# A change to a kernel

A Trainium2 kernel in Tile. Each change is traced through the code before it is run; then its result is given, and at the end why.

## The inputs

From the reference program:

~~~python
D_MODEL = 1024
BATCH = 1
SEQ = 1024
DEPTH = 1
HEAD_DIM = 64
A_Q_HEADS = 8
A_KV_HEADS = 2
B_HEADS = 8
D_MIX = (A_Q_HEADS + B_HEADS) * HEAD_DIM
A_Q_W = A_Q_HEADS * HEAD_DIM
A_KV_W = A_KV_HEADS * HEAD_DIM
B_W = B_HEADS * HEAD_DIM
D_IN = A_Q_W + 2 * A_KV_W + 3 * B_W
WINDOW = 128
BLOCK = 128
ROT_DIMS = HEAD_DIM // 4
ROPE_THETA = 500000.0
GRID_W = 64
NA_ROWS_MAX = 8
NA_COLS = 16
N_EXPERTS = 32
TOP_K = 4
D_FF = 1024
SWIGLU_LIMIT = 7.0
SWIGLU_ALPHA = 1.702
MOE_BLOCK = 128
EPS = 1e-5
NEG = -1e30
kernel_name = "hybrid_swa_natten_moe_adaln"
_first_inputs = setup_inputs
_narrow_inputs = setup_inputs
_drawn_inputs = setup_inputs
def setup_inputs(seed: int = 0) -> dict:
    key = jax.random.key(seed)
    ks = jax.random.split(key, 20)
    f32 = jnp.float32
    nrm = lambda k, shape, sc: jax.random.normal(k, shape, f32) * sc
    return {
        "x": nrm(ks[0], (BATCH, SEQ, D_MODEL), 1.0),
        "c": nrm(ks[1], (BATCH, D_MODEL), 1.0),
        "w_ada": nrm(ks[2], (DEPTH, D_MODEL, 6 * D_MODEL), D_MODEL ** -0.5),
        "b_ada": nrm(ks[3], (DEPTH, 6 * D_MODEL), 0.02),
        "w_in": nrm(ks[4], (DEPTH, D_MODEL, D_IN), D_MODEL ** -0.5),
        "sink": nrm(ks[5], (DEPTH, A_Q_HEADS), 1.0),
        "rpb": nrm(ks[6], (DEPTH, B_HEADS, 2 * NA_ROWS_MAX - 1, 2 * NA_COLS - 1), 0.5),
        "g_out_a": 1.0 + nrm(ks[7], (DEPTH, A_Q_W), 0.02),
        "g_out_b": 1.0 + nrm(ks[8], (DEPTH, B_W), 0.02),
        "w_out": nrm(ks[9], (DEPTH, D_MIX, D_MODEL), D_MIX ** -0.5),
        "w_router": nrm(ks[10], (DEPTH, D_MODEL, N_EXPERTS), D_MODEL ** -0.5),
        "b_router": nrm(ks[11], (DEPTH, N_EXPERTS), 0.01),
        "w_gate_up": nrm(ks[12], (DEPTH, N_EXPERTS, D_MODEL, 2 * D_FF), D_MODEL ** -0.5),
        "b_gate_up": nrm(ks[13], (DEPTH, N_EXPERTS, 2 * D_FF), 0.01),
        "w_down": nrm(ks[14], (DEPTH, N_EXPERTS, D_FF, D_MODEL), D_FF ** -0.5),
        "b_down": nrm(ks[15], (DEPTH, N_EXPERTS, D_MODEL), 0.01),
        "g_final": 1.0 + nrm(ks[16], (D_MODEL,), 0.02),
    }
def setup_inputs(seed=0):
    import zlib
    import numpy as np
    out = dict(_first_inputs(seed))
    spreads = {}
    factors = {}
    for name, (base, spread) in spreads.items():
        noise = np.random.default_rng([zlib.crc32(name.encode()), seed]).standard_normal(out[name].shape)
        drawn = base * np.exp(spread * noise) if base else spread * noise
        out[name] = __import__('jax').numpy.asarray(drawn.astype(out[name].dtype))
    for name, factor in factors.items():
        out[name] = (out[name] * factor).astype(out[name].dtype)
    return out
def setup_inputs(seed=0):
    out = dict(_narrow_inputs(seed))
    wider = {'sink': 6.69,
     'g_out_a': 3.14,
     'g_out_b': 3.15,
     'b_gate_up': 12.0,
     'b_down': 12.0,
     'g_final': 3.26}
    for name, times in wider.items():
        mean = out[name].mean()
        out[name] = (mean + times * (out[name] - mean)).astype(out[name].dtype)
    return out
def setup_inputs(seed=0):
    import zlib
    import numpy as np
    out = dict(_drawn_inputs(seed))
    spreads = {}
    factors = {}
    for name, (base, spread) in spreads.items():
        noise = np.random.default_rng([zlib.crc32(name.encode()), seed]).standard_normal(out[name].shape)
        drawn = base * np.exp(spread * noise) if base else spread * noise
        out[name] = __import__('jax').numpy.asarray(drawn.astype(out[name].dtype))
    for name, factor in factors.items():
        out[name] = (out[name] * factor).astype(out[name].dtype)
    return out
~~~

## The kernel

This version passes the check below. Parts that the changes do not touch are left out, as marked.

~~~python
import numpy as np
import concourse.bass as bass
from concourse import mybir
F32 = mybir.dt.float32
F32R = mybir.dt.float32r
I32 = mybir.dt.int32
U32 = mybir.dt.uint32
AF = mybir.ActivationFunctionType
ALU = mybir.AluOpType
AX = mybir.AxisListType
PSUM = bass.MemoryType.PSUM
DRAM = bass.MemoryType.DRAM
D = 1024
S = 1024
NT = 8
KD = 8
E = 32
FF = 1024
EPS = 1e-5
NEG = -1e30
# ... lines 21 to 29 stand in the diff
    pos = np.arange(S, dtype=np.float32)
    inv = (np.float32(500000.0) ** (-np.arange(0, 16, 2, dtype=np.float32) / np.float32(16.0))).astype(np.float32)
    ang = (pos[:, None] * inv[None, :]).astype(np.float32)
    cos, sin = np.cos(ang).astype(np.float32), np.sin(ang).astype(np.float32)
    rope = np.concatenate([cos, cos, -sin, sin], axis=1).astype(np.float32)
    c["rope"] = np.ascontiguousarray(rope.reshape(NT, 128, 32).transpose(1, 0, 2))
    qi = np.arange(128)[:, None]
    kj = np.arange(384)[None, :]
    c["mask_a"] = np.where(np.abs(kj - 128 - qi) <= 128, 0.0, NEG).astype(np.float32)
    col = np.arange(64)
    cs = np.clip(col - 8, 0, 48)
    ok = (col[None, :] >= cs[:, None]) & (col[None, :] < cs[:, None] + 16)
    mc = np.where(ok, 0.0, NEG).astype(np.float32)
    c["mask_c"] = np.concatenate([mc, mc], axis=0)
    m9 = np.zeros((128, 9, 64), np.float32)
    m9[:64, 8] = NEG
    m9[64:, 0] = NEG
    c["mask_i"] = m9
    c["lower"] = (np.arange(128)[:, None] < np.arange(128)[None, :]).astype(np.float32)
    c["iota_e"] = np.tile(np.arange(32, dtype=np.float32), (128, 1))
    c["iota_p"] = np.arange(128, dtype=np.float32)[:, None].copy()
# ... lines 51 to 57 stand in the diff
    def __init__(self, tc, nc, args, dbg=None):
        self.tc, self.nc = tc, nc
# ... lines 60 to 65 stand in the diff
        mm(ps, ll, rh, start=False, stop=False)
        mm(ps, lh, rl, start=False, stop=stop)
    def split(self, hi, lo, src, eng_lo=None):
        nc = self.nc
        nc.scalar.activation(hi, src, AF.Copy)
        (eng_lo or nc.vector).tensor_tensor(lo, src, hi.bitcast(F32), op=ALU.subtract)
    def run(self):
        tc, nc = self.tc, self.nc
        with tc.tile_pool(name="dr", bufs=1, space=DRAM) as dr, tc.tile_pool(name="cp", bufs=1) as cp:
            self.d_q = dr.tile([512, S], F32, name="d_q")
            self.d_k = dr.tile([512, S], F32, name="d_k")
            self.d_v = dr.tile([S, 512], F32, name="d_v")
            self.d_b = dr.tile([120, 64 * 128], F32, name="d_b")
# ... lines 79 to 85 stand in the diff
            nc.sync.dma_start(self.idt, self.ident)
            self.eps = cp.tile([128, 1], F32, name="eps")
            nc.vector.memset(self.eps, EPS)
            self.ones = cp.tile([128, 128], F32, name="ones")
            nc.vector.memset(self.ones, 1.0)
            self.ord_i = cp.tile([1, 32], I32, name="ord_i")
            self.n_i = cp.tile([1, 1], I32, name="n_i")
            ap = tc.alloc_tile_pool(name="ap", bufs=1, side="right")
            self.oA = [ap.tile([128, S], F32, name=f"oA{k}") for k in range(4)]
            self.proj_and_a()
            with tc.tile_pool(name="op", bufs=1, reuse_waits="tile") as op:
                self.oh = op.tile([128, KD, S], F32R, name="oh")
                self.ol = op.tile([128, KD, S], F32R, name="ol")
                self.sq = op.tile([128, 2, S], F32, name="sq")
                self.attention_b(op)
                ap.release()
                if self.dbg.get("stop") != "pre":
                    self.out_proj()
            if self.dbg.get("stop") == "pre":
# ... lines 105 to 108 left out
    def proj_and_a(self):
        tc, nc = self.tc, self.nc
        V, A, P, T = nc.vector, nc.scalar, nc.gpsimd, nc.tensor
        with (
            tc.tile_pool(name="hp", bufs=1) as hp,
            tc.tile_pool(name="ps", bufs=2, space=PSUM) as ps,
        ):
            self.ps = ps
            hh = hp.tile([128, KD, S], F32R, name="hh")
            hl = hp.tile([128, KD, S], F32R, name="hl")
# ... lines 119 to 121 left out
            with tc.tile_pool(name="xp", bufs=1) as xp:
# ... lines 123 to 126 left out
                xt = []
                for i in range(NT):
                    t = xp.tile([128, D], F32, name="xt", bufs=8)
# ... lines 130 to 150 left out
                acc = xp.tile([128, 2048], F32, name="acc")
# ... lines 152 to 164 left out
                for half in range(2):
                    for k in range(KD):
                        pt = ps.tile([128, 512], F32, name="pt")
# ... lines 168 to 175 left out
            with tc.tile_pool(name="pp", bufs=1) as pp:
# ... lines 177 to 186 left out
                kh = pp.tile([128, 2, S], F32R, name="kh")
# ... lines 188 to 192 left out
                wh, wl = self.w_chunk(512)
                for i in range(NT):
# ... lines 195 to 202 left out
                    pt = ps.tile([128, 512], F32, name="pt")
# ... lines 204 to 209 left out
                for g in range(2):
                    wh, wl = self.w_chunk(256 * g)
# ... lines 212 to 214 left out
                for n in range(2):
                    wh, wl = self.w_chunk(1792 + 256 * n)
                    for i in range(NT):
                        p = ps.tile([128, 512], F32, name="pm")
                        self.t_form(p[:, :256], i, wh, wl, slice(0, 256))
                        st = pp.tile([128, 512], F32, name="st", bufs=3)
                        A.activation(st[:, :256], p[:, :256], AF.Copy)
                        nc.sync.dma_start(self.d_v[i * 128:(i + 1) * 128, n * 256:(n + 1) * 256], st[:, :256])
                for n in range(2):
                    for d, c0, sc in ((self.d_q, 768, 0.125), (self.d_k, 1280, 1.0)):
                        wh, wl = self.w_chunk(c0 + 256 * n)
                        for f in range(2):
                            for t in range(2):
                                p = ps.tile([128, 512], F32, name="pm")
                                fs, ts = slice(f * 128, f * 128 + 128), slice(t * 512, t * 512 + 512)
                                for k in range(KD):
                                    self.mm3(p, wh[:, k, fs], wl[:, k, fs], hh[:, k, ts], hl[:, k, ts], k == 0, k == 7)
                                st = pp.tile([128, 512], F32, name="st", bufs=3)
# ... lines 233 to 235 left out
    def w_chunk(self, c0):
        nc, pp = self.nc, self.pp
        lo = pp.tile([128, KD, 256], F32R, name="wlo", bufs=2)
        hi = pp.tile([128, KD, 256], F32R, name="whi", bufs=2)
        for kk in range(2):
            ks = slice(4 * kk, 4 * kk + 4)
            raw = pp.tile([128, 4, 256], F32, name="wraw", bufs=2)
# ... lines 243 to 250 left out
    def rope_op(self, t, i):
        P = self.nc.gpsimd
# ... lines 253 to 260 left out
    def q_tile(self, i, wh, wl):
# ... lines 262 to 267 left out
        pt = ps.tile([128, 512], F32, name="pt")
# ... lines 269 to 273 left out
        for u in range(2):
            src = ptv[64 * u:64 * u + 64]
# ... lines 276 to 278 left out
    def att_a(self, i, g, q):
        nc, pp, ps = self.nc, self.pp, self.ps
        V, A, T = nc.vector, nc.scalar, nc.tensor
        kh, kl, vh, vl = self.kA
# ... lines 283 to 307 left out
        for n in range(nk):
            pt = ps.tile([128, 512], F32, name="pt")
# ... lines 310 to 317 left out
        ts = slice(i * 128, (i + 1) * 128)
# ... lines 319 to 321 left out
    def ada_rest(self, ccol):
        nc, pp, ps = self.nc, self.pp, self.ps
        V = nc.vector
        brow = pp.tile([1, 1024], F32, name="brow", bufs=1)
        for n in range(4):
            c0 = 2048 + 1024 * n
            acc = pp.tile([128, 1024], F32, name="aacc", bufs=1)
# ... lines 329 to 362 left out
    def attention_b(self, op):
        tc, nc = self.tc, self.nc
        V, A, P, T = nc.vector, nc.scalar, nc.gpsimd, nc.tensor
        with (
            tc.tile_pool(name="bp", bufs=2, reuse_waits="tile") as bp,
            tc.tile_pool(name="pb", bufs=2, space=PSUM) as pb,
        ):
# ... lines 370 to 377 left out
            pt = pb.tile([128, 512], F32, name="ptb")
# ... lines 379 to 384 left out
            for i in range(NT):
                raw = bp.tile([128, 512], F32, name="vBr")
                nc.sync.dma_start(raw, self.d_v[i * 128:(i + 1) * 128, :])
                self.split(vh[:, i, :], vl[:, i, :], raw, P)
            for h in range(8):
                te = bp.tile([128, 14, 64], F32, name="te")
                for u in range(2):
                    src = bass.AP(tensor=self.d_b.tensor, offset=self.d_b.offset + (h * 15 + 1 - u) * 8192 + 63,
# ... lines 393 to 407 left out
                kh = bp.tile([128, S], F32R, name="kBh")
                kl = bp.tile([128, S], F32R, name="kBl")
                self.split(kh, kl, kr)
                for i in range(NT):
                    if i < 2:
                        k0, w, b = 0, 512, te[:, 6 - 2 * i:14 - 2 * i, :]
                    elif i < 6:
                        k0, w, b = 128 * (i - 2), 576, ti
                    else:
                        s0 = 2 if i == 6 else 0
                        k0, w, b = 512, 512, te[:, s0:s0 + 8, :]
# ... lines 419 to 421 left out
    def att_b(self, bp, pb, h, i, q, kh, kl, vh, vl, k0, w, bias, o2):
        nc = self.nc
        V, A, T = nc.vector, nc.scalar, nc.tensor
        ts = slice(i * 128, (i + 1) * 128)
# ... lines 426 to 441 left out
        pt = pb.tile([128, 512], F32, name="ptb")
# ... lines 443 to 447 left out
        if nk == 5:
            pt = pb.tile([128, 512], F32, name="ptb")
# ... lines 450 to 458 left out
        A.activation(o2[64 * u:64 * u + 64, ts], o[:64, 0:128], AF.Copy)
    def out_proj(self):
        tc, nc = self.tc, self.nc
        V, A, P, T = nc.vector, nc.scalar, nc.gpsimd, nc.tensor
        idt, ones = self.idt, self.ones
        with (
            tc.tile_pool(name="qp", bufs=1, reuse_waits="tile") as qp,
            tc.tile_pool(name="pq", bufs=1, space=PSUM) as pq,
        ):
            bc = {}
            for n, nm in enumerate(("gate_m", "shift_f", "scale_f")):
                bc[nm] = qp.tile([128, D], F32, name=nm)
                nc.sync.dma_start(bc[nm], self.d_mod[0:1, 1024 * n:1024 * n + 1024].to_broadcast([128, 1024]))
            V.tensor_scalar(bc["scale_f"], bc["scale_f"], 1.0, None, op0=ALU.add)
            wr = qp.tile([128, KD, 32], F32, name="wr")
# ... lines 474 to 476 left out
            bd = qp.tile([32, D], F32, name="bd")
            nc.sync.dma_start(bd, self.b_down[0])
            lo32 = qp.tile([128, 128], F32, name="lo32")
            nc.sync.dma_start(lo32, self.lower)
            ie = qp.tile([128, 32], F32, name="ie")
            nc.sync.dma_start(ie, self.iota_e)
            ip = qp.tile([128, 1], F32, name="ip")
            nc.sync.dma_start(ip, self.iota_p)
            cap = qp.tile([128, 32], F32, name="cap")
            nc.sync.dma_start(cap, self.caps)
# ... lines 487 to 495 stand in the diff
                raw = qp.tile([128, D], F32, name="wor", bufs=2)
                nc.sync.dma_start(raw, self.w_out[0, k * 128:(k + 1) * 128, :])
                self.split(wh[:, k, :], wl[:, k, :], raw, P if k % 2 else V)
            sqr = qp.tile([128, 2, NT], F32, name="sqr")
            ps2 = pq.tile([128, 512], F32, name="pt", bufs=2)
            psv = ps2[:, 0:32].rearrange("p (a i t) -> p a i t", a=2, t=2)
            for a in range(2):
                for i in range(NT):
                    T.matmul(psv[:, a, i, :], self.sq[:, a, i * 128:(i + 1) * 128], ones[:, 0:2], start=True, stop=True)
            A.activation(sqr, psv[:, :, :, 0], AF.Sqrt, bias=self.eps, scale=1.0 / 512)
# ... lines 506 to 508 left out
            for i in range(NT):
                ts = slice(i * 128, (i + 1) * 128)
                xt = qp.tile([128, D], F32, name="xt", bufs=2)
                nc.sync.dma_start(xt, self.x[0, ts, :])
                ya = qp.tile([128, D], F32, name="ya", bufs=2)
                for m in range(2):
                    cs = slice(512 * m, 512 * m + 512)
                    pp = [pq.tile([128, 512], F32, name="pab", bufs=4) for _ in range(2)]
                    for a in range(2):
                        for k in range(4):
                            self.mm3(pp[a], self.oh[:, 4 * a + k, ts], self.ol[:, 4 * a + k, ts], wh[:, 4 * a + k, cs], wl[:, 4 * a + k, cs],
                                     k == 0, k == 3)
                    A.activation(ya[:, cs], pp[0], AF.Copy, scale=sqr[:, 0, i:i + 1])
                    V.scalar_tensor_tensor(ya[:, cs], pp[1], sqr[:, 1, i:i + 1], ya[:, cs], op0=ALU.mult, op1=ALU.add)
                P.tensor_tensor(ya, ya, bc["gate_m"], op=ALU.mult)
# ... lines 524 to 532 left out
                ht = qp.tile([128, KD, 128], F32, name="ht", bufs=2)
                for m in range(2):
                    pt = pq.tile([128, 512], F32, name="pt", bufs=2)
# ... lines 536 to 546 left out
    def route(self, qp, pr, i, macc, lo32, ie, ip, bd, pq):
        nc = self.nc
        V, A, P, T = nc.vector, nc.scalar, nc.gpsimd, nc.tensor
# ... lines 550 to 568 left out
        V.tensor_reduce(mk, oh.rearrange("p j e -> p e j"), axis=AX.X, op=ALU.add)
# ... lines 570 to 572 left out
        V.tensor_tensor(rk, oh, pr[:, None, 192:224].to_broadcast([128, 4, 32]), op=ALU.mult)
        V.tensor_reduce(w[:, 4, :], rk, axis=AX.X, op=ALU.add)
        pi = qp.tile([128, 4], I32, name="pi", bufs=2)
        V.scalar_tensor_tensor(pi, ixf, float(PITCH), w[:, 4, :], op0=ALU.mult, op1=ALU.add)
        V.tensor_tensor(macc, macc, mk, op=ALU.add)
        pair = qp.tile([128, 4, 2], I32, name="pair", bufs=2)
        V.tensor_scalar(pair[:, :, 0], ip.to_broadcast([128, 4]), float(128 * i), None, op0=ALU.add)
        V.tensor_copy(pair.bitcast(F32)[:, :, 1], gt)
        for j in range(4):
            s = nc.gpsimd.indirect_dma_start(out=self.d_l, out_offset=bass.IndirectOffsetOnAxis(ap=pi[:, j:j + 1], axis=0),
                                             in_=pair[:, j, :], in_offset=None)
            for o in self.scat:
                self.tc.declare_no_dep(s.ins, o.ins, reason="other rows of the lists")
            self.scat.append(s)
        V.tensor_tensor(oh, oh, gt[:, :, None].to_broadcast([128, 4, 32]), op=ALU.mult)
        gd = qp.tile([128, 32], F32, name="gd", bufs=2)
        V.tensor_reduce(gd, oh.rearrange("p j e -> p e j"), axis=AX.X, op=ALU.add)
        T.transpose(pr[:32, 256:384], gd, self.idt)
        gT = qp.tile([32, 128], F32, name="gT", bufs=2)
        V.tensor_copy(gT, pr[:32, 256:384])
        yi = qp.tile([128, D], F32, name="yi", bufs=2)
        for m in range(2):
# ... lines 595 to 601 stand in the diff
        pc = pq.tile([128, 512], F32, name="pr", bufs=2)
        T.matmul(pc[:, 0:32], self.ones, macc, start=True, stop=True)
        T.matmul(pc[:32, 32:34], macc, self.ones[:, 0:2], start=True, stop=True)
        w = qp.tile([128, 12, 32], F32, name="rw")
        col = qp.tile([32, 4], F32, name="rcol")
        V.tensor_scalar(w[:, 0, :], ie, -1.0, 31.0, op0=ALU.mult, op1=ALU.add)
        V.scalar_tensor_tensor(w[:32, 1, :], pc[:32, 0:32], 32.0, w[:32, 0, :], op0=ALU.mult, op1=ALU.add)
        V.tensor_scalar(col[:, 0:1], ip[:32], -1.0, 31.0, op0=ALU.mult, op1=ALU.add)
        V.scalar_tensor_tensor(col[:, 1:2], pc[:32, 32:33], 32.0, col[:, 0:1], op0=ALU.mult, op1=ALU.add)
        V.tensor_scalar(w[:32, 2, :], w[:32, 1, :], col[:, 1:2], None, op0=ALU.is_gt)
        V.tensor_reduce(col[:, 2:3], w[:32, 2, :], axis=AX.X, op=ALU.add)
        V.tensor_scalar(w[:32, 3, :], ie[:32], col[:, 2:3], None, op0=ALU.is_equal)
        V.tensor_copy(col[:, 3:4], pc[:32, 32:33])
        T.matmul(pc[:, 64:96], ip[:32].to_broadcast([32, 128]), w[:32, 3, :], start=True, stop=True)
        V.tensor_copy(self.ord_i, pc[0:1, 64:96])
        T.matmul(pc[:, 96:128], col[:, 3:4].to_broadcast([32, 128]), w[:32, 3, :], start=True, stop=True)
# ... lines 618 to 621 left out
        V.tensor_tensor(w[:, 6, :], cnt, cap, op=ALU.subtract)
        th = qp.tile([128, 8], F32, name="thr")
        V.tensor_scalar(th, ie[:, 0:8], 128.0, None, op0=ALU.mult)
        g8 = qp.tile([128, 32, 8], F32, name="g8")
        V.tensor_tensor(g8, w[:, 6, :, None].to_broadcast([128, 32, 8]), th[:, None, :].to_broadcast([128, 32, 8]),
                        op=ALU.is_gt)
        nb = w[:, 7, :]
        V.tensor_reduce(nb, g8, axis=AX.X, op=ALU.add)
        V.tensor_reduce(th[:, 0:1], nb, axis=AX.X, op=ALU.add)
        V.tensor_copy(self.n_i, th[0:1, 0:1])
        T.transpose(pc[:32, 128:256], nb, self.idt)
# ... lines 633 to 637 left out
        st = w[:, 8, :]
        V.tensor_copy(st, pc[:, 256:288])
        V.tensor_tensor(w[:, 9, :], st, nb, op=ALU.add)
        V.tensor_scalar(w[:, 9, :], w[:, 9, :], ip, None, op0=ALU.is_gt)
        V.tensor_scalar(w[:, 10, :], st, ip, None, op0=ALU.is_le)
        V.tensor_tensor(w[:, 9, :], w[:, 9, :], w[:, 10, :], op=ALU.mult)
        it = qp.tile([128, 2], F32, name="itf")
        V.tensor_tensor(w[:, 10, :], w[:, 9, :], order, op=ALU.mult)
        V.tensor_reduce(it[:, 0:1], w[:, 10, :], axis=AX.X, op=ALU.add)
        V.tensor_scalar(w[:, 11, :], st, ip, None, op0=ALU.subtract)
        V.scalar_tensor_tensor(w[:, 11, :], w[:, 11, :], -128.0, cap, op0=ALU.mult, op1=ALU.add)
        V.tensor_tensor(w[:, 11, :], w[:, 11, :], w[:, 9, :], op=ALU.mult)
        V.tensor_reduce(it[:, 1:2], w[:, 11, :], axis=AX.X, op=ALU.add)
# ... lines 651 to 695 stand in the diff
                n, kind, c, kh = seq[m]
                e = reg(n)
                t = wp.tile([128, 4, 512], F32, name="wr", bufs=RAW)
                rows = slice(512 * kh, 512 * kh + 512)
                if kind == "g":
                    w = self.w_gate_up[0]
                    for u in range(2):
                        nc.sync.dma_start(
                            t[:, :, 256 * u:256 * u + 256],
                            w[bass.ds(e, 1), rows, 1024 * u + 256 * c:1024 * u + 256 * c + 256]
                            .rearrange("a (k p) n -> p (a k) n", p=128))
                else:
                    w = self.w_down[0]
                    nc.sync.dma_start(t, w[bass.ds(e, 1), rows, 512 * c:512 * c + 512]
# ... lines 710 to 812 stand in the diff
        with (
            tc.tile_pool(name="rp", bufs=1) as rp,
            tc.tile_pool(name="pr", bufs=1, space=PSUM) as pr,
        ):
            end = nc.values_load(self.n_i[0:1, 0:1], min_val=0, max_val=MAXITEMS)
            with tc.For_i(0, end, 1) as i:
                it = rp.tile([1, 2], I32, name="it")
                nc.sync.dma_start(it, self.d_it[bass.ds(i, 1), :])
                e = nc.sync.value_load(it[0:1, 0:1], min_val=0, max_val=E - 1)
                off = nc.sync.value_load(it[0:1, 1:2], min_val=0, max_val=PITCH - 128)
                ls = rp.tile([128, 2], I32, name="ls")
                lv = self.d_l.rearrange("(e s) t -> e s t", e=E)
                nc.sync.dma_start(ls, lv[bass.ds(e, 1), bass.ds(off, 128), :].rearrange("a s t -> (a s) t"))
                bias = rp.tile([128, 2048], F32, name="bias")
                nc.sync.dma_start(bias[0:1, :], self.b_gate_up[0][bass.ds(e, 1), :])
                P.partition_broadcast(bias, bias[0:1, :])
                x = rp.tile([128, D], F32, name="x")
                P.indirect_dma_start(out=x, out_offset=None, in_=self.d_h2,
                                     in_offset=bass.IndirectOffsetOnAxis(ap=ls[:, 0:1], axis=0))
                h = rp.tile([128, FF], F32, name="h")
                def transposed(src):
                    t = rp.tile([128, KD, 128], F32, name="t", bufs=2)
                    for m in range(2):
                        pt = pr.tile([128, 512], F32, name="pt", bufs=2)
                        for k in range(4):
                            T.transpose(pt[:, k * 128:(k + 1) * 128], src[:, (4 * m + k) * 128:(4 * m + k + 1) * 128],
                                        self.idt)
                        V.tensor_copy(t[:, 4 * m:4 * m + 4, :], pt.rearrange("p (k t) -> p k t", k=4))
                    return t
                xt = transposed(x)
                for f in range(4):
                    w = rp.tile([128, KD, 512], F32, name="w", bufs=2)
                    for u in range(2):
                        c0 = 1024 * u + 256 * f
                        nc.sync.dma_start(w[:, :, 256 * u:256 * u + 256],
                                          self.w_gate_up[0][bass.ds(e, 1), :, c0:c0 + 256]
                                          .rearrange("a (k p) n -> p (a k) n", p=128))
                    p = pr.tile([128, 512], F32, name="p", bufs=2)
                    for k in range(KD):
                        T.matmul(p, xt[:, k, :], w[:, k, :], start=k == 0, stop=k == KD - 1)
                    g = rp.tile([128, 512], F32, name="g", bufs=2)
                    V.tensor_tensor(g.rearrange("p (u n) -> p u n", u=2), p.rearrange("p (u n) -> p u n", u=2),
                                    bias.rearrange("p (u n) -> p u n", u=2)[:, :, 256 * f:256 * f + 256], op=ALU.add)
# ... lines 856 to 858 left out
                    A.activation(sg, g[:, 0:256], AF.Sigmoid, scale=ALPHA)
                    V.tensor_tensor(sg, sg, g[:, 0:256], op=ALU.mult)
                    V.scalar_tensor_tensor(h[:, 256 * f:256 * f + 256], g[:, 256:512], 1.0, sg, op0=ALU.add, op1=ALU.mult)
                ht = transposed(h)
                y = rp.tile([128, D], F32, name="y")
                for c in range(2):
                    w = rp.tile([128, KD, 512], F32, name="w", bufs=2)
                    nc.sync.dma_start(w, self.w_down[0][bass.ds(e, 1), :, 512 * c:512 * c + 512]
                                      .rearrange("a (k p) n -> p (a k) n", p=128))
                    p = pr.tile([128, 512], F32, name="p", bufs=2)
# ... lines 869 to 876 stand in the diff
        with tc.tile_pool(name="fp", bufs=1, reuse_waits="tile") as fp:
            gf = fp.tile([128, D], F32, name="gf")
            nc.sync.dma_start(gf, self.d_mod[0:1, 3072:4096].to_broadcast([128, 1024]))
            gn = fp.tile([128, D], F32, name="gn")
            nc.sync.dma_start(gn, self.g_final.to_broadcast([128, 1024]))
            for i in range(NT):
                ts = slice(i * 128, (i + 1) * 128)
# ... lines 884 to 890 stand in the diff
                A.activation(y, x2, AF.Square, accum_out=ss[:, 0:1])
                A.activation(ss[:, 1:2], ss[:, 0:1], AF.Sqrt, bias=self.eps, scale=1.0 / D)
                V.reciprocal(ss[:, 1:2], ss[:, 1:2])
                V.scalar_tensor_tensor(y, x2, ss[:, 1:2], gn, op0=ALU.mult, op1=ALU.mult)
                nc.sync.dma_start(self.out[0, ts, :], y)
_INS = ['x', 'c', 'w_ada', 'b_ada', 'w_in', 'sink', 'rpb', 'g_out_a', 'g_out_b', 'w_out', 'w_router', 'b_router',
        'w_gate_up', 'b_gate_up', 'w_down', 'b_down', 'g_final']
def kernel(**inputs):
    import concourse.bacc as bacc
# ... lines 900 to 903 left out
    for name in _INS:
        a = np.ascontiguousarray(inputs[name])
# ... lines 906 to 908 left out
    for name, a in arrays.items():
        args[name[3:]] = nc.dram_tensor(name, a.shape, mybir.dt.from_np(a.dtype), kind="ExternalInput").ap()
    args["out"] = nc.dram_tensor("out", (1, S, D), F32, kind="ExternalOutput").ap()
# ... lines 912 to 915 left out
~~~

## The check

Each version is built for the chip and then run in the instruction-level simulator with its race detector on. The run must end, and the outputs must be finite and agree with the reference within bounds. A version can fail by a data race, a semaphore race, a deadlock, NaN or inf, wrong values, a read of memory that it has not written, or a refusal by the build. The simulator fills memory that was never written with NaN and refuses most reads of bytes that still belong to an earlier tile. Tile gives a tile its slot at its first write; tiles of one tag take their slots in the order in which the code first writes them, while other ready work may be reordered; a deadlock over slots is found when the kernel is built.

## Change 1, to the kernel above

~~~diff
--- before.py
+++ after.py
@@ -21,9 +21,44 @@
 LIM = 7.0
 ALPHA = 1.702
 PITCH = 1152
-ROWS = 1152
+ROWS = S + PITCH
 MAXITEMS = 64
-PLAN = [640, 512, 512, 384, 384] + [256] * 5 + [128] * 22
+PLAN = [576, 512, 448, 320, 320, 256, 256, 256, 192, 192] + [128] * 8 + [64] * 14
+def visits():
+    v = []
+    for r, cap in enumerate(PLAN):
+        off = 0
+        while off < cap:
+            end = min(cap, off + 512)
+            blocks = []
+            while off < end:
+                n = 128 if end - off >= 128 else 64
+                blocks.append((off, n))
+                off += n
+            v.append(("H" if len(blocks) > 1 else "L", r, blocks))
+    return v
+def merged(vis):
+    cost = lambda n: sum(2.75 if b[1] == 128 else 1.85 for b in vis[n][2])
+    streams = []
+    for st in "HL":
+        q = []
+        for n, v in enumerate(vis):
+            if v[0] == st:
+                q += [(n, "g", f, kh) for f in range(4) for kh in range(2)]
+                q += [(n, "d", c, kh) for c, kh in
+                      ([(0, 0), (0, 1), (1, 0), (1, 1)] if st == "H" else [(0, 0), (1, 0), (0, 1), (1, 1)])]
+        streams.append(q)
+    hq, lq = streams
+    out, pe = [], 0.0
+    rate = (len(hq) + len(lq)) / sum(cost(p[0]) for p in hq + lq)
+    i = j = 0
+    while i < len(hq) or j < len(lq):
+        heavy = j >= len(lq) or (i < len(hq) and len(out) >= pe * rate)
+        p = hq[i] if heavy else lq[j]
+        i, j = i + heavy, j + (not heavy)
+        out.append(p)
+        pe += cost(p[0])
+    return out
 def constants():
     c = {}
     c["ident"] = np.eye(128, dtype=np.float32)
@@ -51,7 +86,7 @@
     caps = np.array(PLAN, np.float32)
     c["caps"] = np.tile(caps, (128, 1)).astype(np.float32)
     dummy = np.zeros((E * PITCH, 2), np.int32)
-    dummy[:, 0] = S + np.arange(E * PITCH) % 128
+    dummy[:, 0] = S + np.arange(E * PITCH) % PITCH
     c["lst0"] = dummy
     return c
 class Kernel:
@@ -60,6 +95,7 @@
         self.dbg = dbg or {}
         self.__dict__.update(args)
         self.scat = []
+        self.added = [[], []]
     def mm3(self, ps, lh, ll, rh, rl, start, stop):
         mm = self.nc.tensor.matmul
         mm(ps, lh, rh, start=start, stop=False)
@@ -79,7 +115,7 @@
             self.d_mod = dr.tile([1, 4096], F32, name="d_mod")
             self.d_x2 = dr.tile([S, D], F32, name="d_x2")
             self.d_h2 = dr.tile([ROWS, D], F32, name="d_h2")
-            self.d_y = dr.tile([ROWS, D], F32, name="d_y")
+            self.d_y = [dr.tile([ROWS, 512], F32, name=f"d_y{c}") for c in range(2)]
             self.d_l = dr.tile([E * PITCH, 2], I32, name="d_l")
             self.d_it = dr.tile([128, 2], I32, name="d_it")
             self.idt = cp.tile([128, 128], F32, name="idt")
@@ -487,9 +523,13 @@
             nc.sync.dma_start(self.d_l, self.lst0)
             zero = qp.tile([128, 128], F32, name="zero")
             P.memset(zero, 0.0)
-            for d in (self.d_h2, self.d_y):
-                nc.sync.dma_start(d[S:ROWS].rearrange("p (a b) -> p a b", b=128),
-                                  zero[:, None, :].to_broadcast([128, 8, 128]))
+            for d in (self.d_h2, *self.d_y):
+                for r in range(S, ROWS, 128):
+                    n = d.shape[1] // 128
+                    w = nc.sync.dma_start(d[r:r + 128].rearrange("p (a b) -> p a b", b=128),
+                                          zero[:, None, :].to_broadcast([128, n, 128]))
+                    if d is not self.d_h2:
+                        self.added[d is self.d_y[1]].append(w)
             wl = qp.tile([128, KD, D], F32R, name="wol")
             wh = qp.tile([128, KD, D], F32R, name="woh")
             for k in range(KD):
@@ -595,7 +635,8 @@
             pb = pq.tile([128, 512], F32, name="pab", bufs=4)
             T.matmul(pb, gT, bd[:, 512 * m:512 * m + 512], start=True, stop=True)
             A.activation(yi[:, 512 * m:512 * m + 512], pb, AF.Copy)
-        nc.sync.dma_start(self.d_y[i * 128:(i + 1) * 128, :], yi)
+            self.added[m].append(
+                nc.sync.dma_start(self.d_y[m][i * 128:(i + 1) * 128, :], yi[:, 512 * m:512 * m + 512]))
     def rank(self, qp, pq, macc, ie, ip, cap):
         nc = self.nc
         V, A, P, T = nc.vector, nc.scalar, nc.gpsimd, nc.tensor
@@ -651,45 +692,27 @@
         iti = qp.tile([128, 2], I32, name="iti")
         V.tensor_copy(iti, it)
         nc.sync.dma_start(self.d_it, iti)
-    def visits(self):
-        v = []
-        for r, cap in enumerate(PLAN):
-            off = 0
-            while off < cap:
-                blocks = []
-                while off < cap and len(blocks) < 3:
-                    blocks.append((off, 128))
-                    off += 128
-                v.append((r, blocks))
-        heavy = [u for u in v if len(u[1]) > 1]
-        light = [u for u in v if len(u[1]) == 1]
-        out = []
-        for n, u in enumerate(heavy):
-            out.append(u)
-            a, b = n * len(light) // len(heavy), (n + 1) * len(light) // len(heavy)
-            out += light[a:b]
-        return out
     def experts(self):
         tc, nc = self.tc, self.nc
         V, A, P, T = nc.vector, nc.scalar, nc.gpsimd, nc.tensor
-        vis = self.visits()
+        RAW, HOT, LOOK = 4, 3, 2
+        vis = visits()
+        seq = merged(vis)
+        M = len(seq)
+        nxt, prev = {}, {}
+        for st in "HL":
+            mine = [n for n, v in enumerate(vis) if v[0] == st]
+            for x, y in zip(mine, mine[1:]):
+                nxt[x], prev[y] = y, x
+        regs, raw, cooked, lists, blk = {}, {}, {}, {}, {}
+        lv = self.d_l.rearrange("(e s) t -> e s t", e=E)
         with (
             tc.tile_pool(name="wp", bufs=1, reuse_waits="tile") as wp,
             tc.tile_pool(name="pw", bufs=1, space=PSUM) as pw,
         ):
-            self.wp, self.pw = wp, pw
-            RAW, HI = 6, 3
-            seq = []
-            for n, (r, blocks) in enumerate(vis):
-                seq += [(n, "g", f, kh) for f in range(4) for kh in range(2)]
-                if len(blocks) == 1:
-                    seq += [(n, "d", c, kh) for kh in range(2) for c in range(2)]
-                else:
-                    seq += [(n, "d", c, kh) for c in range(2) for kh in range(2)]
-            regs, raw, cooked, blk = {}, {}, {}, {}
             def reg(n):
                 if n not in regs:
-                    r = vis[n][0]
+                    r = vis[n][1]
                     regs[n] = nc.sync.value_load(self.ord_i[0:1, r:r + 1], min_val=0, max_val=E - 1)
                 return regs[n]
             def load(m):
@@ -710,103 +733,172 @@
                                       .rearrange("a (k p) n -> p (a k) n", p=128))
                 raw[m] = t
             def cook(m):
-                lo = wp.tile([128, 4, 512], F32R, name="wl", bufs=HI)
-                hi = wp.tile([128, 4, 512], F32R, name="wh", bufs=HI)
-                self.split(hi, lo, raw.pop(m), P if m % 4 == 3 else V)
+                lo = wp.tile([128, 4, 512], F32R, name="wl", bufs=HOT)
+                hi = wp.tile([128, 4, 512], F32R, name="wh", bufs=HOT)
+                self.split(hi, lo, raw.pop(m), P if m % 3 == 2 else V)
                 cooked[m] = (hi, lo)
-            def prep(n):
-                r, blocks = vis[n]
+            def get_lists(n):
+                st, r, blocks = vis[n]
                 e = reg(n)
-                bs = []
-                brow = wp.tile([1, 2048], F32, name="brow", bufs=1)
-                nc.sync.dma_start(brow, self.b_gate_up[0][bass.ds(e, 1), :])
-                bias = wp.tile([128, 2048], F32, name="bias", bufs=2)
-                P.partition_broadcast(bias, brow)
-                lv = self.d_l.rearrange("(e s) t -> e s t", e=E)
+                ls = []
                 for off, nt in blocks:
-                    ls = wp.tile([128, 2], I32, name="ls", bufs=8)
-                    nc.sync.dma_start(ls, lv[bass.ds(e, 1), off:off + 128, :].rearrange("a s t -> (a s) t"))
-                    xg = wp.tile([128, D], F32, name="xg", bufs=2)
-                    P.indirect_dma_start(out=xg, out_offset=None, in_=self.d_h2,
-                                         in_offset=bass.IndirectOffsetOnAxis(ap=ls[:, 0:1], axis=0))
-                    bs.append(dict(ls=ls, xg=xg, bias=bias))
-                blk[n] = bs
+                    t = wp.tile([128, 2], I32, name="ls" + st, bufs=12 if st == "H" else 4)
+                    for p0 in range(0, 128, nt):
+                        nc.sync.dma_start(t[p0:p0 + nt], lv[bass.ds(e, 1), off:off + nt, :].rearrange("a s t -> (a s) t"))
+                    ls.append(t)
+                lists[n] = ls
+            def get_bias(n):
+                st = vis[n][0]
+                bias = wp.tile([128, 2048], F32, name="bias" + st, bufs=1)
+                nc.sync.dma_start(bias[0:1, :], self.b_gate_up[0][bass.ds(reg(n), 1), :])
+                P.partition_broadcast(bias, bias[0:1, :])
+                for b in blk[n]:
+                    b["bias"] = bias
+            def get_rows(n, j):
+                st, r, blocks = vis[n]
+                off, nt = blocks[j]
+                ls = lists[n][j]
+                xg = wp.tile([128, D], F32, name="xg", bufs=2)
+                P.indirect_dma_start(out=xg[:nt], out_offset=None, in_=self.d_h2,
+                                     in_offset=bass.IndirectOffsetOnAxis(ap=ls[:nt, 0:1], axis=0))
+                blk.setdefault(n, []).append(dict(st=st, nt=nt, ls=ls, xg=xg))
+            def turn(src, dst, nt, k0):
+                n = src.shape[1] // 128
+                hi, lo = dst
+                step = 512 // nt
+                for m in range(0, n, step):
+                    c = min(step, n - m)
+                    pt = pw.tile([128, 512], F32, name="pt", bufs=2)
+                    for k in range(c):
+                        T.transpose(pt[:, k * nt:(k + 1) * nt], src[:, (m + k) * 128:(m + k + 1) * 128],
+                                    self.idt[:nt, :nt])
+                    self.split(hi[:, k0 + m:k0 + m + c, :], lo[:, k0 + m:k0 + m + c, :],
+                               pt[:, :c * nt].rearrange("p (k t) -> p k t", k=c))
+            def parts(name, b):
+                st = b["st"]
+                bufs = 4 if st == "H" else 2 if name == "x" else 1
+                if b["nt"] == 128:
+                    t = wp.tile([128, 2, KD, 128], F32R, name=name + "f", tag=name + st, bufs=bufs)
+                    return t, (t[:, 0], t[:, 1])
+                t = wp.tile([128, KD, 128], F32R, name=name + "s", tag=name + st, bufs=bufs)
+                return t, (t[:, :, 0:64], t[:, :, 64:128])
             def xform(b):
-                xh = wp.tile([128, KD, 128], F32R, name="xh", bufs=4)
-                xl = wp.tile([128, KD, 128], F32R, name="xl", bufs=4)
-                for m in range(2):
-                    pt = pw.tile([128, 512], F32, name="pt", bufs=2)
-                    for k in range(4):
-                        T.transpose(pt[:, k * 128:(k + 1) * 128], b["xg"][:, (4 * m + k) * 128:(4 * m + k + 1) * 128],
-                                    self.idt)
-                    self.split(xh[:, 4 * m:4 * m + 4, :], xl[:, 4 * m:4 * m + 4, :],
-                               pt.rearrange("p (k t) -> p k t", k=4))
-                b["x"] = (xh, xl)
-                b["h"] = (wp.tile([128, KD, 128], F32R, name="hh", bufs=4),
-                          wp.tile([128, KD, 128], F32R, name="hl", bufs=4))
+                b["xt"], b["x"] = parts("x", b)
+                turn(b["xg"][:b["nt"]], b["x"], b["nt"], 0)
             def glu(b, p, f):
-                t = wp.tile([128, 512], F32, name="t", bufs=2)
-                a = wp.tile([128, 256], F32, name="a", bufs=2)
+                nt = b["nt"]
+                t = wp.tile([128, 512], F32, name="t", bufs=2)[:nt]
+                a = wp.tile([128, 256], F32, name="a", bufs=2)[:nt]
                 bv = b["bias"].rearrange("p (u n) -> p u n", u=2)[:, :, 256 * f:256 * f + 256]
-                V.tensor_tensor(t.rearrange("p (u n) -> p u n", u=2), p.rearrange("p (u n) -> p u n", u=2), bv, op=ALU.add)
+                t2 = t.rearrange("p (u n) -> p u n", u=2)
+                V.tensor_tensor(t2, p[128 - nt:128].rearrange("p (u n) -> p u n", u=2), bv[128 - nt:128], op=ALU.add)
+                if nt == 64:
+                    V.tensor_tensor(t, p[0:64], t, op=ALU.add)
                 V.tensor_scalar(t[:, 0:256], t[:, 0:256], LIM, None, op0=ALU.min)
                 V.tensor_scalar(t[:, 256:512], t[:, 256:512], LIM, -LIM, op0=ALU.min, op1=ALU.max)
                 A.activation(a, t[:, 0:256], AF.Sigmoid, scale=ALPHA)
                 V.tensor_tensor(a, a, t[:, 0:256], op=ALU.mult)
                 V.scalar_tensor_tensor(a, t[:, 256:512], 1.0, a, op0=ALU.add, op1=ALU.mult)
-                pt = pw.tile([128, 512], F32, name="pt", bufs=2)
-                for u in range(2):
-                    T.transpose(pt[:, u * 128:(u + 1) * 128], a[:, u * 128:(u + 1) * 128], self.idt)
-                hh, hl = b["h"]
-                self.split(hh[:, 2 * f:2 * f + 2, :], hl[:, 2 * f:2 * f + 2, :],
-                           pt[:, 0:256].rearrange("p (k t) -> p k t", k=2))
+                if "h" not in b:
+                    b["ht"], b["h"] = parts("h", b)
+                turn(a, b["h"], nt, 2 * f)
+            def leave(b, p, c):
+                nt = b["nt"]
+                yt = wp.tile([128, 512], F32, name="y", bufs=4)
+                y = yt[:nt]
+                g = b["ls"].bitcast(F32)[:, 1:2]
+                A.activation(y, p[128 - nt:128], AF.Copy, scale=g[128 - nt:128])
+                if nt == 64:
+                    V.scalar_tensor_tensor(y, p[0:64], g[0:64], y, op0=ALU.mult, op1=ALU.add)
+                s = P.indirect_dma_start(
+                    out=self.d_y[c], out_offset=bass.IndirectOffsetOnAxis(ap=b["ls"][:nt, 0:1], axis=0),
+                    in_=y, in_offset=None, compute_op=ALU.add)
+                mine, before = b["mates"][c]
+                others = [o for o in self.added[c] if o not in mine]
+                before += others
+                for o in mine:
+                    tc.declare_no_dep(s.ins, o.ins, reason="other rows")
+                for o in before:
+                    tc.add_manual_dep(s.ins, o.ins.name, mybir.DependencyInfo(
+                        mybir.DependencyClass.Sync, mybir.DependencyReason.DATA), reason="accumulation")
+                mine.append(s)
+                self.added[c] = [o for o in self.added[c] if o in mine] + [s]
             def mm(m):
                 n, kind, c, kh = seq[m]
+                st = vis[n][0]
                 hi, lo = cooked.pop(m)
+                mm = T.matmul
                 for b in blk[n]:
-                    lh, ll = b["x"] if kind == "g" else b["h"]
                     if kh == 0:
-                        b["p", kind, c] = pw.tile([128, 512], F32, name="acc", bufs=6)
+                        b["p", kind, c] = pw.tile([128, 512], F32, name="acc" + st, bufs=4 if st == "H" else 2)
                     p = b["p", kind, c]
-                    for k in range(4):
-                        kk = 4 * kh + k
-                        self.mm3(p, lh[:, kk, :], ll[:, kk, :], hi[:, k, :], lo[:, k, :], kk == 0, kk == 7)
+                    if b["nt"] == 128:
+                        lh, ll = b["x"] if kind == "g" else b["h"]
+                        for k in range(4):
+                            kk = 4 * kh + k
+                            self.mm3(p, lh[:, kk, :], ll[:, kk, :], hi[:, k, :], lo[:, k, :], kk == 0, kk == 7)
+                    else:
+                        w = b["xt"] if kind == "g" else b["ht"]
+                        for k in range(4):
+                            kk = 4 * kh + k
+                            if kk < 7:
+                                mm(p, w[:, kk, :], hi[:, k, :], start=kk == 0, stop=False)
+                            mm(p[0:64], w[:, kk, 0:64], lo[:, k, :], start=False, stop=False)
+                            if kk == 7:
+                                mm(p, w[:, kk, :], hi[:, k, :], start=False, stop=True)
                     if kh == 1:
-                        if kind == "g":
-                            glu(b, p, c)
-                        else:
-                            if "y" not in b:
-                                b["y"] = wp.tile([128, D], F32, name="y", bufs=2)
-                            A.activation(b["y"][:, 512 * c:512 * c + 512], p, AF.Copy,
-                                         scale=b["ls"].bitcast(F32)[:, 1:2])
-                            if c == 1:
-                                P.indirect_dma_start(
-                                    out=self.d_y, out_offset=bass.IndirectOffsetOnAxis(ap=b["ls"][:, 0:1], axis=0),
-                                    in_=b["y"], in_offset=None, compute_op=ALU.add)
-            M = len(seq)
-            LOOK = 2
-            prep(0)
-            for m in range(min(RAW, M)):
+                        (glu if kind == "g" else leave)(b, p, c)
+            first = [min(n for n, v in enumerate(vis) if v[0] == st) for st in "HL"]
+            todo = {}
+            for n in first:
+                get_lists(n)
+            for m in range(RAW):
                 load(m)
-            for b in blk[0]:
-                xform(b)
-            for m in range(min(LOOK, M)):
+            nl = RAW
+            for n in first:
+                for j in range(len(vis[n][2])):
+                    get_rows(n, j)
+                    xform(blk[n][j])
+                get_bias(n)
+                mates = [([], []), ([], [])]
+                for b in blk[n]:
+                    b["mates"] = mates
+                if n in nxt:
+                    get_lists(nxt[n])
+            for m in range(LOOK):
                 cook(m)
-            nl = min(RAW, M)
             for m in range(M):
                 n, kind, c, kh = seq[m]
                 if m + LOOK < M:
                     cook(m + LOOK)
-                if kind == "g" and c == 1 and kh == 0 and n + 1 < len(vis):
-                    prep(n + 1)
-                if kind == "d" and n + 1 < len(vis):
-                    first = [q for q in range(m, -1, -1) if seq[q][1] == "g"][0] + 1
-                    if m - first < len(blk[n + 1]):
-                        xform(blk[n + 1][m - first])
                 mm(m)
                 if nl < M:
                     load(nl)
                     nl += 1
+                if n in nxt:
+                    q = nxt[n]
+                    nb = len(vis[q][2])
+                    at = todo.setdefault(n, 0)
+                    if kind == "g" and c == 3 and kh == 0:
+                        if q in nxt:
+                            get_lists(nxt[q])
+                        get_rows(q, 0)
+                    if kind == "d":
+                        if at == 0:
+                            get_bias_at = q
+                        if at < nb:
+                            if at + 1 < nb:
+                                get_rows(q, at + 1)
+                            xform(blk[q][at])
+                        if at == 3:
+                            for j in range(4, nb):
+                                get_rows(q, j)
+                                xform(blk[q][j])
+                            get_bias(q)
+                            mates = [([], []), ([], [])]
+                            for b in blk[q]:
+                                b["mates"] = mates
+                        todo[n] = at + 1
     def rest(self):
         tc, nc = self.tc, self.nc
         V, A, P, T = nc.vector, nc.scalar, nc.gpsimd, nc.tensor
@@ -869,8 +961,9 @@
                     for k in range(KD):
                         T.matmul(p, ht[:, k, :], w[:, k, :], start=k == 0, stop=k == KD - 1)
                     A.activation(y[:, 512 * c:512 * c + 512], p, AF.Copy, scale=ls.bitcast(F32)[:, 1:2])
-                P.indirect_dma_start(out=self.d_y, out_offset=bass.IndirectOffsetOnAxis(ap=ls[:, 0:1], axis=0),
-                                     in_=y, in_offset=None, compute_op=ALU.add)
+                for c in range(2):
+                    P.indirect_dma_start(out=self.d_y[c], out_offset=bass.IndirectOffsetOnAxis(ap=ls[:, 0:1], axis=0),
+                                         in_=y[:, 512 * c:512 * c + 512], in_offset=None, compute_op=ALU.add)
     def finish(self):
         tc, nc = self.tc, self.nc
         V, A, P, T = nc.vector, nc.scalar, nc.gpsimd, nc.tensor
@@ -884,7 +977,8 @@
                 x2 = fp.tile([128, D], F32, name="x2", bufs=8)
                 nc.sync.dma_start(x2, self.d_x2[ts, :])
                 y = fp.tile([128, D], F32, name="yf", bufs=4)
-                nc.sync.dma_start(y, self.d_y[ts, :])
+                for c in range(2):
+                    nc.sync.dma_start(y[:, 512 * c:512 * c + 512], self.d_y[c][ts, :])
                 V.tensor_tensor(y, y, gf, op=ALU.mult)
                 P.tensor_tensor(x2, x2, y, op=ALU.add)
                 ss = fp.tile([128, 2], F32, name="ssf", bufs=4)
~~~

### Trace

1. The diff, in order.
 - `ROWS` becomes 1024 + 1152 = 2176. `PLAN` is new, and `visits()` and `merged()` form an H and an L stream.
 - The dummy list rows become `S + idx % PITCH`, and `self.added` is new.
 - `d_y` is split into two [2176, 512] DRAM tiles. The zero fill and the `yi` stores are split to match.
 - `experts`: RAW 4, HOT 3. Tags are `lsH/L`, `biasH/L`, `xg`, `xH/L`, `hH/L`, `t`, `a`, `y`, and PSUM `pt`, `accH`, `accL`. 64-row blocks pack hi and lo in one stationary operand. Accumulates get declared non-dependencies and manual dependencies.
 - `rest` and `finish` use both halves of `d_y`.

2. `PLAN` has 10 + 8 + 14 = 32 entries, so `caps` is [128, 32]. Rank 0 (576) gives an H visit (0,128)…(384,128) and an L visit (512,64). Rank 2 (448) gives three 128 blocks and a 64. Ranks 3 and 4 give 128, 128, 64. H has 10 visits of 2 to 4 blocks, L has 1 + 8 + 14 = 23. Nothing exceeds four blocks, so `range(4, nb)` is empty.

3. Do the leftovers still fit `rest`? With cap 64 and count 1024 the excess is 960. The thresholds 0..896 give 8 items, the last offset is 64 + 896 = 960, and 960 + 128 = 1088 ≤ 1152. Total items are at most 4096/128 + 32 = 64 = `MAXITEMS`. This closes.

4. Dummy rows: slot s of any expert names row 1024 + s, at most 2175. The zero loop runs r = 1024, 1152, …, 2048, nine times 128 rows, over `d_h2` and both `d_y`. Every gathered or accumulated dummy row is written, and its gate bits are 0, which read as 0.0.

5. SBUF, per partition:
 - `wr` 32 KiB, `wl` and `wh` 48, biases 16, `xg` 8, `xH` 32, `hH` 32, `xL` 16, `hL` 8, `t` 4, `a` 2, `y` 8: 206 KiB = 210944 bytes.
 - The lists are 16 slots padded to 32 bytes: 512.
 - `cp` shows 512 + 512 + 32 + 128 + 32 = 1216.
 - The sum is 212672. The Trainium skill's SBUF page gives 224 − 16 KiB, about 208 KiB usable, or 212992. It fits, by a few hundred bytes at most. The old sum was 206 KiB too (48+48+8+16+8+64+4+2+8) with 256 bytes of lists, so growth is 256 bytes.
 - PSUM: 2 + 4 + 2 = 8 banks, exactly full.

6. Is the 64-row arithmetic right? `w[:, kk, :]` holds xh in columns 0:64 and xl in 64:128. `mm(p, w, hi, start=kk == 0)` puts xh·wh in rows 0:64 and xl·wh in 64:128. `mm(p[0:64], w[:, kk, 0:64], lo)` adds xh·wl to the top rows, whose bits the first full matmul set. The last full matmul carries stop. By the skill's PSUM page, a matmul without `first_mm` adds where the bit is set; no other start falls in this bank, since an `acc` tile has it alone.
 `glu` adds p[64:128] to bias[64:128] (both inputs start at 64) into t[0:64], then p[0:64] to t (both start at 0). Each takes one PSUM input, and the bias enters once. `leave` scales p[64:128] by g[64:128], then adds p[0:64]·g[0:64]. Are g[64:128] bytes written? `for p0 in range(0, 128, nt)` loads the same 64 entries twice, so yes.

7. `turn` with nt = 64: n = 8, step = 8, 8·64 = 512 columns, one bank; the identity is `idt[:64, :64]`. For `a`, n = 2, c = 2, written at k0 = 2f. With nt = 128, step = 4 and m = 0, 4. All of `x` and, after f = 3, all of `h` is written before being read. GpSimd only splits `raw` in `cook`, which is SBUF; the PSUM splits use the default Vector.

8. Weight slots: at trip m, cook(m+2) makes the third hi/lo pair, m and m+1 being live, and HOT = 3. load(m+4) takes a raw slot whose cook was emitted already. At the end `m + LOOK < M` and `nl < M` stop both. First trips: load 0..3, cook 0, 1.

9. Can `xg` with two slots deadlock over two streams? Worst moment: L' block 0 and H' block 0 are gathered, then an H "d" piece emits `get_rows(q, 1)` before `xform(blk[q][0])`. That is a third tile. The gather needs a release, and the transposes of H' block 0 depend only on a finished gather, on `pt` and on an `xH` slot, whose old tiles were last read by "g" pieces emitted earlier. So they run and free a slot from the pool. At the next piece L'0 and H'1 are live, and H'2 waits for H'1's transposes in the same way. Slots come from a free pool, so L'0 need not leave first. No cycle.

10. Other tags: lists are live for n, n+1, n+2: 12 for H, 3 of 4 for L. `bias` with one slot is refilled after the last "d" of n, when the last `glu` reader was already emitted. `hL` with one slot is first written in the next visit, after "d" of the last. L's "d" order (0,0),(1,0),(0,1),(1,1) opens two `accL`; there are two. H holds four per c.

11. Accumulates, first H visit: h1 has `before` = 9 zero writes + 8 `yi` stores, each given a manual Sync dependency. h2 finds others = [] but keeps `before`, with no dependency on h1. All four mates of one c leave inside one `mm(m)`, so no L accumulate slips between. The next L takes others = [h1..h4] and becomes the only entry; the next H visit depends on it. The skill's DMA page warns that overlapping accumulates lose additions. Unordered mates belong to one expert, where tokens are distinct and dummy rows follow the slot (step 4), so no row is shared. H and L parts of rank 0 are ordered.

12. `mates` and `bias` of q are set at the fourth "d" piece of n, before q's first mm. `get_rows(q, 0)` comes at "g", c = 3, kh = 0, with lists loaded one visit earlier. `rest` and `finish` address both halves with matching 512-column slices.

13. Forecast: no fault has been found. The riskiest new access is the set of unordered accumulates into `d_y[c]`, closed by `dummy[:, 0] = S + np.arange(E * PITCH) % PITCH` with the `before` dependencies. What remains is the narrow SBUF margin and the builder's handling of the manual dependencies.

Verdict before the run: it passes the check (chance of passing: 77 in 100).

### Result

The version passed the check.

## Why change 1 passed

A near version deadlocked:

~~~text
DeadlockException: Deadlock detected!
Tile y_10125 (needed by I-10126, InstActivation from kernel.py::806) is waiting for a slot of tag 'y' (without tag= or offset=, a tile's tag is its name) of pool 'wp' (bufs=2); all of that tag's slots are held by y_10097, y_10111.
Tile xg_10472 (needed by I-10475, InstDMACopy from kernel.py::757) is waiting for a slot of tag 'xg' (without tag= or offset=, a tile's tag is its name) of pool 'wp' (bufs=2); all of that tag's slots are held by xg_10144, xg_10423.
[cut]
~~~

From that version to this one (the hunks that bear on the fault; 7 others are left out):

~~~diff
--- before.py
+++ after.py
@@ -115,5 +116,5 @@
             self.d_x2 = dr.tile([S, D], F32, name="d_x2")
             self.d_h2 = dr.tile([ROWS, D], F32, name="d_h2")
-            self.d_y = dr.tile([ROWS, D], F32, name="d_y")
+            self.d_y = [dr.tile([ROWS, 512], F32, name=f"d_y{c}") for c in range(2)]
             self.d_l = dr.tile([E * PITCH, 2], I32, name="d_l")
             self.d_it = dr.tile([128, 2], I32, name="d_it")
@@ -800,20 +805,23 @@
             def leave(b, p, c):
                 nt = b["nt"]
-                if "y" not in b:
-                    b["y"] = wp.tile([128, D], F32, name="y", bufs=2)
-                y = b["y"][:nt, 512 * c:512 * c + 512]
+                yt = wp.tile([128, 512], F32, name="y", bufs=4)
+                y = yt[:nt]
                 g = b["ls"].bitcast(F32)[:, 1:2]
                 A.activation(y, p[128 - nt:128], AF.Copy, scale=g[128 - nt:128])
                 if nt == 64:
                     V.scalar_tensor_tensor(y, p[0:64], g[0:64], y, op0=ALU.mult, op1=ALU.add)
-                b["left"] = b.get("left", 0) + 1
-                if b["left"] == 2:
-                    s = P.indirect_dma_start(
-                        out=self.d_y, out_offset=bass.IndirectOffsetOnAxis(ap=b["ls"][:nt, 0:1], axis=0),
-                        in_=b["y"][:nt], in_offset=None, compute_op=ALU.add)
-                    mine = b["mates"]
-                    for o in mine:
-                        tc.declare_no_dep(s.ins, o.ins, reason="other rows")
-                    mine.append(s)
+                s = P.indirect_dma_start(
+                    out=self.d_y[c], out_offset=bass.IndirectOffsetOnAxis(ap=b["ls"][:nt, 0:1], axis=0),
+                    in_=y, in_offset=None, compute_op=ALU.add)
+                mine, before = b["mates"][c]
+                others = [o for o in self.added[c] if o not in mine]
+                before += others
+                for o in mine:
+                    tc.declare_no_dep(s.ins, o.ins, reason="other rows")
+                for o in before:
+                    tc.add_manual_dep(s.ins, o.ins.name, mybir.DependencyInfo(
+                        mybir.DependencyClass.Sync, mybir.DependencyReason.DATA), reason="accumulation")
+                mine.append(s)
+                self.added[c] = [o for o in self.added[c] if o in mine] + [s]
             def mm(m):
                 n, kind, c, kh = seq[m]
~~~

The place most likely to break was the output tile in `leave`. For an H visit the "d" order is (0,0), (0,1), (1,0), (1,1), so `leave` runs for up to four blocks at c = 0 before any block reaches c = 1.

The near version took one [128, D] tile per block with `bufs=2`. It scattered only when `b["left"] == 2`, so both slots stayed held until c = 1. Its message shows this: `y_10125` waits while `y_10097` and `y_10111` hold both slots of tag 'y'. They are likely three blocks of one H visit. Its second line has `xg_10472` waiting too. The rest is cut, so the full cycle through `xg` is not shown.

Here `yt = wp.tile([128, 512], F32, name="y", bufs=4)` is made per block and per c. It is filled and then read by its own accumulate into `self.d_y[c]` in the same call. No `y` slot waits for a later piece of weights, and the bytes stay at 8 KiB. Splitting `d_y` gives each half its own target.

The deciding rule, that a tile waits until a slot of its tag is released, comes from the message. That the release came too late follows from the code.

On a chip. No chip run of this version is shown, and a pass in the simulator leaves that open.

The trace in hindsight. Outcome right, but the deciding tag was never examined: step 10, "Other tags", tests lists, bias, `hL` and the accumulators, while `y` appears only as bytes in step 5.

Step 11 is false in "`before` = 9 zero writes + 8 `yi` stores" for h1. With cost 11 for the first H piece and a rate of 33/122.25 = 0.27, `merged` puts four L pieces after it. L visit 0 therefore reaches its eleventh piece before H reaches its tenth. The first L accumulate takes those 17, and h1's `before` holds one entry, the latest L accumulate. Ordering still holds through that chain.

The result settles the narrow SBUF margin and the builder's acceptance of the manual dependencies.

To carry over. When a tile is filled in parts by separate passes over several blocks, count how many blocks open it before the first one is closed and compare that with `bufs`, for output tiles as well as inputs.
